# A change to a kernel

A Trainium2 kernel in raw Bass. Each change is traced through the code before it is run; then its result is given, and at the end why.

## The inputs

From the reference program:

~~~python
D_MODEL = 1024
BATCH = 1
SEQ = 256
DEPTH = 2
CHUNK = 64
MEM_LEN = 256
HEAD_GROUP = 64
A_WIDTH = 384
B_WIDTH = 320
C_WIDTH = 320
MIX_WIDTH = A_WIDTH + B_WIDTH + C_WIDTH
N_MIX_GROUPS = MIX_WIDTH // HEAD_GROUP
C_GROUPS = C_WIDTH // HEAD_GROUP
A_KERNEL = 31
B_KERNEL = 3
GMLP_BLOCK = 128
PROJ_WIDTH = 2 * A_WIDTH + 3 * B_WIDTH + 2 * C_WIDTH
X_HEADS = 4
X_HEAD_DIM = D_MODEL // X_HEADS
D_FF = 2816
N_EXPERTS = 8
TOP_K = 2
D_EXPERT = 3584
N_DENSE = (DEPTH + 1) // 2
N_MOE = DEPTH // 2
EPS = 1e-6
HEAD_DIM = 64
N_HEADS_A = 8
N_HEADS_B = 8
N_KV_HEADS_B = 2
DILATED_BRANCHES = ((128, 1), (512, 4), (2048, 16))
WINDOW_B = 128
REL_BUCKETS = 32
REL_MAX_DIST = 1024
N_REL_HEADS = N_HEADS_A + N_HEADS_B
D_ATTN_IN = (3 * N_HEADS_A + N_HEADS_B + 2 * N_KV_HEADS_B) * HEAD_DIM
D_ATTN_OUT = (N_HEADS_A + N_HEADS_B) * HEAD_DIM
RWKV_HEAD = 64
RWKV_HEADS = D_MODEL // RWKV_HEAD
DECAY_LORA = 64
AAA_LORA = 64
GATE_LORA = 128
D_FF_2 = 4 * D_MODEL
NORM_EPS = 1e-6
def setup_inputs(seed=0):
    out = dict(first_inputs(seed))
    for name, value in second_inputs(seed + 1).items():
        if name != "x":
            out[name + "_2"] = value
    return out
def setup_inputs(seed=0):
    import zlib
    import numpy as np
    out = dict(_drawn_inputs(seed))
    spreads = {}
    factors = {'ln_c_g': 3.19,
     'ln_c_b': 2.718,
     'norm_x_g': 7.948,
     'norm_mem_g': 3.091,
     'attn_sink_2': 8.0,
     'rk_gn_b_2': 5.81,
     'rk_w1_2': 2.864,
     'rk_w2_2': 3.247}
    for name, (base, spread) in spreads.items():
        noise = np.random.default_rng([zlib.crc32(name.encode()), seed]).standard_normal(out[name].shape)
        drawn = base * np.exp(spread * noise) if base else spread * noise
        out[name] = __import__('jax').numpy.asarray(drawn.astype(out[name].dtype))
    for name, factor in factors.items():
        out[name] = (out[name] * factor).astype(out[name].dtype)
    return out
~~~

## The kernel

This version passes the check below. Parts that the changes do not touch are left out, as marked.

~~~python
from contextlib import ExitStack
import numpy as np
import concourse.bass as bass
from concourse import mybir
from concourse.alu_op_type import AluOpType as ALU
F32 = mybir.dt.float32
I32 = mybir.dt.int32
U32 = mybir.dt.uint32
ACT = mybir.ActivationFunctionType
AX_X = mybir.AxisListType.X
P = 128
SEQ = 256
D = 1024
TT = SEQ // P
KC = D // P
EPS = 1e-6
GN_EPS = 64e-5
HEAD = 64
A_W, B_W, C_W = 384, 320, 320
# ... lines 20 to 31 left out
RING = 8
# ... lines 33 to 36 left out
E_DOWN = (2, 2, 2, 1)
# ... lines 38 to 41 left out
        self.sem, self.base = sem, 0
    def at(self, n):
        return self.base + n
    def over(self, n):
        self.base += n
class Chain:
    def __init__(self, eng, counter):
        self.eng, self.counter, self.n = eng, counter, 0
    def do(self, ins):
        ins.then_inc(self.counter.sem, 1)
        self.n += 1
        return self.n
    def wait(self, n=None):
        self.eng.wait_ge(self.counter.sem, self.counter.at(self.n if n is None else n))
    def link(self, ins):
        self.do(ins)
        self.wait()
class Weights:
    def __init__(self, ring, loaded, used):
        self.ring, self.loaded, self.used = ring, loaded, used
# ... lines 62 to 64 left out
class Run:
    def __init__(self, weights, first, pieces):
        self.w, self.first, self.pieces = weights, first, pieces
        self.issued = self.taken = 0
        self.value, self.used_at = {}, {}
    def place(self, u):
        src = self.pieces[u]
        _, a, b = src.shape
        return self.w.slot((self.first + u) % RING)[:, 0:a * b].rearrange("p (a b) -> p a b", a=a)
    def load_until(self, sp, n):
# ... lines 75 to 85 left out
        mm = pe.matmul(out[o:o + HEAD], left[:, o:o + HEAD], right, start=start, stop=stop)
# ... lines 87 to 92 left out
        self.into, self.out = self.kinds[:-1], self.kinds[-1:]
# ... lines 94 to 97 left out
    def load(self, sp, kinds, j, p, first=False):
        for k, src, done in kinds:
            if not first:
                sp.wait_ge(done.sem, done.at(j - 1))
            sp.dma_start(self.weights(k, p), src(j)).then_inc(self.m.mlp["loaded"][k][p].sem, 16)
# ... lines 103 to 108 left out
class Model:
    def __init__(self, nc, I, out, ctx):
        self.nc, self.I, self.out, self.ctx = nc, I, out, ctx
        self.n_tmp = 0
        self.named = {}
        sb, sem = self.sb, self.sem
        self.h = sb("h", [P, TT, D])
        self.xT = sb("xT", [P, KC, SEQ])
# ... lines 117 to 121 left out
        self.ps = ctx.enter_context(nc.psum_tensor("ps", [P, 8, 512], F32))
        self.piece_loaded = [ctx.enter_context(nc.semaphore(f"piece_loaded{i}")) for i in range(RING)]
        self.product_done = sem("product_done")
# ... lines 125 to 135 left out
        self.evac_dve = sem("evac_dve")
        self.evac_act = sem("evac_act")
        self.vec_step = sem("vec_step")
# ... lines 139 to 161 left out
    def tmp(self, ctx, name, shape, dt=F32):
        self.n_tmp += 1
        return self.sb(f"{name}_{self.n_tmp}", shape, dt, ctx)
# ... lines 165 to 167 left out
        sem = self.sem
        s = {n: sem(pre + n) for n in ("gate_done", "up_done", "down_done", "act_done", "hidden_ready")}
        s["loaded"] = [[sem(f"{pre}{kind}{p}_loaded") for p in range(2)] for kind in ("gate", "up", "down")]
        return s
    def load_gain(self, sp):
        sp.dma_start(self.gain_row[:], self.next_gain.broadcast_to([P, D])).then_inc(self.gain_loaded.sem, 16)
    def block(self):
        return self.nc.Block(no_gpsimd_drain=True)
    def col(self, name, c=0):
        t, r = self.col_at[name]
        return self.cols[:, t, r + c:r + c + 1]
    def constants(self):
# ... lines 180 to 207 left out
        with ExitStack() as ctx:
            raw = self.tmp(ctx, "raw", [P, 5, P])
# ... lines 210 to 215 left out
                def _(sp):
                    sp.dma_start(self.h[:], I["x"].rearrange("a (t p) d -> p (a t) d", p=P)).then_inc(x_loaded.sem, 16)
                    sp.wait_ge(step.sem, step.at(1))
                    for t, rows_of in enumerate(tables):
                        for r, n, wide, src in rows_of:
                            sp.dma_start(raw[r:r + n, t, 0:wide], src).then_inc(self.side_loaded.sem, 16)
                    self.run.load_until(sp, 3)
# ... lines 223 to 233 left out
                def _(pe):
                    pe.wait_ge(step.sem, step.at(4))
                    self.turn_scaled(pe, rows)
                    pe.wait_ge(self.side_loaded.sem, self.side_loaded.at(16 * loads))
                    for t in range(5):
                        last = pe.transpose(self.ps[:, 4 + t // 4, (t % 4) * P:(t % 4 + 1) * P], raw[:, t, :], self.ident[:])
                    last.then_inc(cols_turned.sem, 1)
                @block.scalar
                def _(act):
                    act.wait_ge(x_loaded.sem, x_loaded.at(16))
                    for t in range(TT):
                        self.square_rows(act, junk, self.h[:, t, :], stat, t)
                    act.wait_ge(cols_ready.sem, cols_ready.at(2))
                    self.take_turned_scalar(act, "norm_mix_g0", self.xT)
# ... lines 248 to 267 left out
    def keep_running(self, pe, n):
        for _ in range(n):
            pe.matmul(self.ps[:, 7, :].rearrange("p (a b) -> p a b", a=4), self.ident[:], self.cols[:, 0:4, :], start=True, stop=True)
# ... lines 271 to 294 left out
    def norm_turn(self, src, gain, dst, keep_rows=None, loads=None):
# ... lines 296 to 301 left out
                def _(sp):
                    if loads is not None:
                        loads(sp)
                    self.run.load_until(sp, self.run.taken + RING)
                @block.gpsimd
                def _(pool):
                    for t in range(TT):
                        self.rstd_of_rows(pool, stat, t)
                @block.tensor
                def _(pe):
                    self.keep_running(pe, 3)
                    self.turn_scaled(pe, rows)
                @block.scalar
                def _(act):
                    for t in range(TT):
                        self.square_rows(act, junk, src[:, t, :], stat, t)
                    self.take_turned_scalar(act, gain, dst)
                @block.vector
                def _(dve):
                    for t in range(TT):
                        dve.wait_ge(self.rstd_ready.sem, self.rstd_ready.at(t + 1))
                        dve.tensor_scalar(rows[:, t, :], src[:, t, :], stat[:, 2, t:t + 1], None, ALU.mult).then_inc(self.rows_scaled.sem, 1)
                    self.take_turned_vector(dve, gain, dst)
# ... lines 325 to 329 left out
    def close_and_norm(self, src, add, gain, dst):
        with ExitStack() as ctx:
# ... lines 332 to 337 left out
            with self.block() as block:
                @block.sync
                def _(sp):
                    self.run.load_until(sp, self.run.taken + RING)
                @block.gpsimd
                def _(pool):
                    for n in range(2 * TT):
                        self.rstd_of_rows(pool, stat, n)
                @block.tensor
                def _(pe):
                    self.keep_running(pe, 9 if add else 6)
                    self.turn_scaled(pe, rows)
# ... lines 350 to 358 left out
                def _(dve):
                    dve.wait_ge(self.gain_loaded.sem, self.gain_loaded.at(16))
                    for t in range(TT):
                        dve.wait_ge(self.rstd_ready.sem, self.rstd_ready.at(t + 1))
                        scale = stat[:, 2, t:t + 1]
# ... lines 364 to 381 left out
    def norm_beside(self, ctx, src, dst, gain, jobs, load=None, scaled_too=None):
# ... lines 383 to 386 left out
        def scale(c):
            return self.ones[:, 0:1] if gain is None else self.col(gain, c)
        def sync(sp):
            if load is not None:
                load(sp)
        def scalar_first(act):
            if load is not None:
                act.wait_ge(side.sem, side.at(16))
            for t in range(TT):
                self.square_rows(act, junk, src[:, t, :], stat, t)
        def gpsimd(pool):
            for t in range(TT):
                self.rstd_of_rows(pool, stat, t)
        def vector_first(dve, chain):
            for t in range(TT):
                dve.wait_ge(rstd.sem, rstd.at(t + 1))
                dve.tensor_scalar(rows[:, t, :], src[:, t, :], stat[:, 2, t:t + 1], None, ALU.mult).then_inc(scaled.sem, 1)
# ... lines 404 to 432 left out
    def products(self, jobs, extra=None, banks=8, by_vector=None, funcs=None, beside=None, scales=None):
        run = self.run
        first = run.taken
        pieces = sorted({j[0] for j in jobs})
# ... lines 437 to 450 left out
        chain = Chain(self.nc.vector, self.vec_step)
        with self.block() as block:
            @block.sync
            def _(sp):
                if "sync" in beside:
                    beside["sync"](sp)
                run.load_until(sp, first + len(pieces) + RING)
            @block.tensor
            def _(pe):
                seen = set()
                for n, (p, pairs, dst, add) in enumerate(jobs):
                    u = first + p
                    if p not in seen:
                        pe.wait_ge(self.piece_loaded[(run.first + u) % RING], run.value[u])
# ... lines 465 to 468 left out
                    here = run.place(u)
                    for i, (left, right) in enumerate(pairs):
                        mm = pe.matmul(bank(n, dst), left(here), right(here), start=(i == 0), stop=(i == len(pairs) - 1))
                    mm.then_inc(self.product_done.sem, 1)
# ... lines 473 to 477 left out
            def _(dve):
                if extra is not None:
                    extra(dve, chain)
                if "vector_first" in beside:
                    beside["vector_first"](dve, chain)
                for n, (p, pairs, dst, add) in enumerate(jobs):
                    if n not in vector:
                        continue
                    dve.wait_ge(self.product_done.sem, self.product_done.at(n + 1))
                    if add:
                        dve.tensor_tensor(dst, dst, bank(n, dst), ALU.add).then_inc(self.evac_dve.sem, 1)
                    elif n in scales:
                        dve.tensor_scalar(dst, bank(n, dst), scales[n], None, ALU.mult).then_inc(self.evac_dve.sem, 1)
                    else:
                        dve.tensor_copy(dst, bank(n, dst)).then_inc(self.evac_dve.sem, 1)
# ... lines 493 to 495 left out
            def _(act):
                if "scalar_first" in beside:
                    beside["scalar_first"](act)
                for n, (p, pairs, dst, add) in enumerate(jobs):
                    if n in vector:
                        continue
                    act.wait_ge(self.product_done.sem, self.product_done.at(n + 1))
                    act.activation(dst, bank(n, dst), funcs.get(n, ACT.Copy), scale=scales.get(n, 1.0)).then_inc(self.evac_act.sem, 1)
                if "scalar" in beside:
                    beside["scalar"](act)
        run.taken += len(pieces)
        self.vec_step.over(chain.n)
# ... lines 508 to 513 stand in the diff
        return self.named[name]
    def mixer_jobs(self, a_cols, b_cols, c_rows):
        jobs = []
        x = self.xT
        def turned_job(p, o, m, dst):
            jobs.append((p, [(lambda w, c=c: w[:, c, o:o + m], lambda w, c=c: x[:, c, :]) for c in range(KC)], dst, False))
        for p in range(3):
            for i in range(2):
                turned_job(p, i * P, P, a_cols[:, 2 * p + i, :])
        for p, (o, m) in enumerate(C_PIECES):
# ... lines 524 to 526 left out
        for n, part in enumerate(B_ORDER):
            for i, (o, m) in enumerate(B_TILES):
                turned_job(6 + 2 * n + i // 2, o if i < 2 else 0, m, b_cols[0:m, 3 * part + i, :])
        return jobs
    def add_rows(self, x, width, dst, add=True, extra=None, beside=None, banks=None):
        jobs = []
# ... lines 533 to 536 left out
        self.products(jobs, extra, banks=banks or (4 if beside else 8), beside=beside)
    def cols_jobs(self, x, p, n, dst, first):
        return [(p, [(lambda w, c=c, i=i: w[:, c, i * P:(i + 1) * P], lambda w, c=c: x[:, c, :]) for c in range(KC)],
                 dst[:, first + i, :], False) for i in range(n)]
    def hybrid_mixer(self, l, memory, memory_g, memory_rows=None):
        if l:
            self.norm_turn(self.h, f"norm_mix_g{l}", self.xT)
# ... lines 544 to 566 left out
    def mixer_middle(self, l, a_cols, b_cols, c_rows, y, ctx):
# ... lines 568 to 585 left out
        mixed, affine_ready = self.sig("gate_mixed"), self.sig("affine_ready")
        ps = self.ps
# ... lines 588 to 592 left out
        jobs = self.mixer_jobs(a_cols, b_cols, c_rows)
# ... lines 594 to 603 left out
        def tensor(pe, n):
# ... lines 605 to 615 left out
            if n == A_JOBS + C_JOBS + 6:
                pe.wait_ge(wsT_ready.sem, wsT_ready.at(1))
                for t in range(TT):
# ... lines 619 to 621 left out
                    last.then_inc(mixed.sem, 1)
# ... lines 623 to 632 left out
        def gpsimd(pool):
            for i in range(4):
                pool.wait_ge(v_ready.sem, v_ready.at(i + 1))
                pool.tensor_scalar(var[:, i:i + 1], mv[:, i, 1:2], EPS, 1.0, ALU.add, ALU.mult).then_inc(self.pool_step.sem, 1)
                pool.wait_ge(self.pool_step.sem, self.pool_step.at(i + 1))
                pool.tensor_tensor(rstd[:, i:i + 1], var[:, i:i + 1], self.neg_half[:, 0:1], ALU.pow).then_inc(var_ready.sem, 1)
        def vector(dve, chain):
# ... lines 640 to 644 left out
            for k in range(A_TAPS):
                for i in range(A_TILES):
# ... lines 647 to 649 left out
                    else:
                        chain.wait(chain.n - A_TILES + 1)
                        ins = dve.scalar_tensor_tensor(conv[:, i, :], gated[:, i, k:k + SEQ], w, conv[:, i, :], ALU.mult, ALU.add)
# ... lines 653 to 699 left out
        self.products(jobs, banks=BANKS, by_vector=by_vector, funcs=funcs,
                      beside={"sync": loads, "tensor": tensor, "scalar": scalar, "gpsimd": gpsimd, "vector": vector})
# ... lines 702 to 705 left out
    def group_norm_turn(self, y, gain, dst):
        G = D // HEAD
        squared, rstd_ready = self.sig("groups_squared"), self.sig("groups_rstd")
        with ExitStack() as ctx:
            sq = self.tmp(ctx, "sq", [P, TT, D])
# ... lines 711 to 713 left out
                def _(sp):
                    self.run.load_until(sp, self.run.taken + RING)
                @block.scalar
                def _(act):
                    for t in range(TT):
                        act.activation(sq[:, t, :], y[:, t, :], ACT.Square).then_inc(squared.sem, 1)
                    self.take_turned_scalar(act, gain, dst)
                @block.gpsimd
                def _(pool):
                    for t in range(TT):
                        pool.wait_ge(self.vec_step.sem, self.vec_step.at(t + 1))
                        pool.tensor_scalar(s[:, 1, t, :], s[:, 0, t, :], 1.0 / HEAD, EPS, ALU.mult, ALU.add).then_inc(self.pool_step.sem, 1)
                        pool.wait_ge(self.pool_step.sem, self.pool_step.at(t + 1))
                        pool.tensor_tensor(s[:, 2, t, :], s[:, 1, t, :], self.neg_half[:, 0:G], ALU.pow).then_inc(rstd_ready.sem, 1)
                @block.tensor
                def _(pe):
                    self.keep_running(pe, 4)
                    self.turn_scaled(pe, y)
# ... lines 732 to 747 left out
    def attend(self, heads, o_rows, scale, qT, kT, v, ahead):
        with ExitStack() as ctx:
# ... lines 750 to 764 left out
            with self.block() as block:
                @block.sync
                def _(sp):
                    self.run.load_until(sp, self.run.taken + RING)
                    ahead(sp)
                @block.tensor
                def _(pe):
                    def score(h):
                        if h >= 2:
                            pe.wait_ge(probs.sem, probs.at(per_tile * (h - 1)))
                        for t in range(TT):
                            pairs = list(zip(qT(h, t), kT(h)))
# ... lines 777 to 839 left out
    def attend_pairs(self, heads, oT, qT, kT, v, bias, sinks, first_sink, ahead):
        pairs = heads // 2
        with ExitStack() as ctx:
# ... lines 843 to 857 left out
            with self.block() as block:
                @block.sync
                def _(sp):
                    self.run.load_until(sp, self.run.taken + RING)
                    bias.load(sp, range(4, heads), bias_used)
                    self.load_gain(sp)
                    ahead(sp)
# ... lines 865 to 920 left out
                def _(dve):
                    def maximum(j):
# ... lines 923 to 935 left out
                        if j in with_sink:
                            chain.link(ins)
                            some = sinks[:, 2 * j - first_sink:2 * j - first_sink + 2].unsqueeze(2).to_broadcast([P, 2, TT])
                            ins = dve.tensor_tensor(of_pair(nms, j), of_pair(nm, j), some, ALU.add)
# ... lines 940 to 968 left out
    def turn_only(self, rows, dst, loads=None):
        with self.block() as block:
            @block.sync
            def _(sp):
                self.run.load_until(sp, self.run.taken + RING)
                if loads is not None:
                    loads(sp)
            @block.tensor
            def _(pe):
                for c in range(KC):
                    for t in range(TT):
                        last = pe.transpose(self.ps[:, c // 2, (c % 2) * SEQ + t * P:(c % 2) * SEQ + (t + 1) * P],
                                            rows[:, t, c * P:(c + 1) * P], self.ident[:])
                    last.then_inc(self.turned.sem, 1)
            @block.vector
            def _(dve):
                for b in range(0, KC // 2, 2):
                    dve.wait_ge(self.turned.sem, self.turned.at(2 * b + 2))
                    dve.tensor_copy(dst[:, 2 * b:2 * b + 2, :], self.ps[:, b, :].rearrange("p (a s) -> p a s", a=2))
            @block.scalar
            def _(act):
                for b in range(1, KC // 2, 2):
                    act.wait_ge(self.turned.sem, self.turned.at(2 * b + 2))
                    act.activation(dst[:, 2 * b:2 * b + 2, :], self.ps[:, b, :].rearrange("p (a s) -> p a s", a=2), ACT.Copy)
# ... lines 993 to 1018 left out
    def ffn(self, plan, next_run, early, dst, add, also=None):
        s = self.mlp
        n = plan.chunks
        pairs = (n - 2) // 2
        ps = self.ps
# ... lines 1024 to 1067 left out
                            pe.wait_ge(s["loaded"][k][p].sem, s["loaded"][k][p].at(16 * (arrived + 1)))
# ... lines 1069 to 1077 left out
                        pe.wait_ge(s["loaded"][2][p].sem, s["loaded"][2][p].at(16 * (arrived + 1)))
# ... lines 1079 to 1153 left out
            def _(sp):
                sp.dma_start(self.out.rearrange("a (t p) d -> p (a t) d", p=P), src[:]).then_inc(self.out_stored.sem, 16)
                sp.wait_ge(self.out_stored.sem, self.out_stored.at(16))
# ... lines 1157 to 1159 left out
        pieces = by_cols(w[:, 0:2 * A_W], 256)
# ... lines 1161 to 1181 left out
        first = sum(E_DOWN[:p])
# ... lines 1183 to 1215 left out
        self.run = next_run
    def route(self, ctx, router, table, items_e, items_v, n_items, slot_no):
        I, ps = self.I, self.ps
        V, K, E = VIRTUAL, MAX_ITEMS + 1, N_EXPERTS
        tmp = self.tmp
        before = tmp(ctx, "before", [P, P])
# ... lines 1222 to 1228 left out
        first, second, chosen, wts, rank = (tmp(ctx, n, [P, TT, E]) for n in ("first", "second", "chosen", "wts", "rank"))
        gap, ex, den, w1, w2 = (tmp(ctx, n, [P, TT, 1]) for n in ("gap", "ex", "den", "w1", "w2"))
# ... lines 1231 to 1236 left out
        chain = Chain(self.nc.vector, self.vec_step)
        with self.block() as block:
            @block.gpsimd
            def _(pool):
                pool.iota(slot_no[:], [[1, SLOTS]], base=0, channel_multiplier=0, allow_small_or_imprecise_dtypes=True)
                pool.iota(v_no[:], [[1, V]], base=0, channel_multiplier=0, allow_small_or_imprecise_dtypes=True)
                pool.iota(e_no[:], [[0, MAX_TILES], [1, E]], base=0, channel_multiplier=0, allow_small_or_imprecise_dtypes=True)
                pool.iota(k_no[:], [[1, K], [0, V]], base=0, channel_multiplier=0, allow_small_or_imprecise_dtypes=True)
                pool.affine_select(out=before[:], in_=self.ones[:], compare_op=ALU.is_gt, fill=0.0, base=0,
                                   pattern=[[1, P]], channel_multiplier=-1).then_inc(self.pool_done.sem, 1)
# ... lines 1247 to 1261 left out
            def _(act):
                act.wait_ge(gap_ready.sem, gap_ready.at(1))
                act.activation(ex[:], gap[:], ACT.Exp).then_inc(exp_ready.sem, 1)
            @block.vector
            def _(dve):
                tt, ts, stt, link = dve.tensor_tensor, dve.tensor_scalar, dve.scalar_tensor_tensor, chain.link
# ... lines 1268 to 1316 left out
    def expert_items(self, ctx, rows, table, items_e, items_v, n_items, slot_no, next_run):
        ps, s = self.ps, self.moe
        K, V, E = MAX_ITEMS, VIRTUAL, N_EXPERTS
        FB, LOW = E_WIDE // P, 4
        n, downs = E_CHUNKS, len(E_DOWN)
        tmp = self.tmp
# ... lines 1323 to 1347 left out
        loaded = [[x.sem for x in xs] for xs in self.expert_loaded]
# ... lines 1349 to 1352 left out
        with self.block() as block:
            @block.sync
            def _(sp):
                self.load_gain(sp)
                count = items(sp)
                def load(e, free, k):
# ... lines 1359 to 1363 left out
                    for p in range(downs):
                        first = sum(E_DOWN[:p])
# ... lines 1366 to 1514 left out
                def _(sp):
                    self.run.load_until(sp, self.run.taken + RING)
                @block.scalar
                def _(act):
                    for t in range(TT):
                        self.square_rows(act, junk, src[:, t, :], stat, t)
                @block.gpsimd
                def _(pool):
                    for t in range(TT):
                        self.rstd_of_rows(pool, stat, t)
# ... lines 1525 to 1537 left out
    def bias_rows(self, ctx):
        I = self.I
        H = 16
        self.bias_line = self.nc.dram_tensor("bias_line", [H, DIST], F32)
        self.bias_many = self.nc.dram_tensor("bias_many", [H, P, DIST], F32)
        loaded, done = self.sig("bias_parts_loaded"), self.sig("bias_made")
# ... lines 1544 to 1549 left out
        def sync(sp):
            sp.dma_start(table[:], I["rel_table_2"]).then_inc(loaded.sem, 16)
            sp.dma_start(of_bucket[:], I["bucket_of_distance"]).then_inc(loaded.sem, 16)
            sp.dma_start(mask[:], I["distance_mask"]).then_inc(loaded.sem, 16)
# ... lines 1554 to 1566 left out
    def attention_mixer(self, u, ahead):
        I = self.I
        HA, HB = 8, 8
        with ExitStack() as ctx:
# ... lines 1571 to 1575 left out
            bias = Bias(self, self.tmp(ctx, "bias", [P, 4, TT, SEQ]), HA + HB)
# ... lines 1577 to 1628 left out
        self.add_rows(self.xT, 256, u, add=False)
    def second_plan(self, l, base):
        I = self.I
        g, _, d = self.ffn_sources(I["mlp_w1_2"][l], None, I["mlp_w2_2"][l])
        return Plan(self, I["mlp_w1_2"].shape[2] // CHUNK, g, None, d, base)
class Bias:
    def __init__(self, model, ring, heads):
        self.m, self.ring, self.heads = model, ring, heads
        self.loaded = [model.sig(f"bias_loaded{i}") for i in range(4)]
    def load(self, sp, heads, used=None):
        for h in heads:
            if h >= 4:
                sp.wait_ge(used.sem, used.at(h - 3))
            for t in range(TT):
                src = bass.AP(self.m.bias_many.ap().tensor, h * P * DIST + (SEQ - 1) - t * P, [[DIST - 1, P], [1, SEQ]])
                sp.dma_start(self.ring[:, h % 4, t, :], src).then_inc(self.loaded[h % 4].sem, 16)
    def wait(self, eng, h):
        s = self.loaded[h % 4]
        eng.wait_ge(s.sem, s.at(16 * TT * (h // 4 + 1)))
    def tile(self, h):
        return self.ring[:, h % 4]
    def over(self):
        for s in self.loaded:
            s.over(16 * TT * self.heads // 4)
# ... lines 1653 to 1681 left out
class Rwkv:
    def __init__(self, model, ctx):
        self.m = m = model
        tmp = m.tmp
        self.r, self.k = tmp(ctx, "r", [P, KC, SEQ]), tmp(ctx, "k", [P, KC, SEQ])
        self.v = tmp(ctx, "v", [P, TT, D])
        self.g_low = tmp(ctx, "g_low", [P, 2, SEQ])
# ... lines 1689 to 1693 left out
        self.S0 = [tmp(ctx, "S0", [P, 2, HEAD]) for _ in range(2)]
        self.gn_eps = tmp(ctx, "gn_eps", [P, 4])
        self.cleared = model.sig("rwkv_state_cleared")
    def place_low(self, ctx):
        tmp = self.m.tmp
        self.w1, self.a1 = tmp(ctx, "w1", [P, KC, 2, HEAD]), tmp(ctx, "a1", [P, KC, 2, HEAD])
        self.g1 = tmp(ctx, "g1", [P, KC, 2, P])
        self.w2, self.a2 = tmp(ctx, "w2", [P, D]), tmp(ctx, "a2", [P, D])
        self.into = tmp(ctx, "into_heads", [P, KC, D // HEAD])
        self.outof = tmp(ctx, "out_of_heads", [D // HEAD, D])
        self.loaded = self.m.sig("rwkv_tables_loaded")
    def loads(self, sp):
        I, n = self.m.I, 0
        def load(dst, src):
            sp.dma_start(dst, src).then_inc(self.loaded.sem, 16)
        for d in range(2):
            for dst, name in ((self.w1, "rk_w1_2"), (self.a1, "rk_a1_2"), (self.g1, "rk_g1_2")):
                load(dst[:, :, d, :], I[name][0, d].rearrange("(c p) l -> p c l", p=P))
        for dst, name in ((self.w2, "rk_w2_2"), (self.a2, "rk_a2_2")):
            load(dst[:], I[name][0].rearrange("d l n -> (d l) n"))
        load(self.into[:], I["rows_of_heads"])
        load(self.outof[:], I["heads_of_rows"])
        load(self.keep[:], I["kept_places"].rearrange("d p n -> p d n"))
        load(self.level[:], I["level_places"].rearrange("d p n -> p d n"))
        load(self.same[:], I["same_head"])
        load(self.eyes[:], I["identities"])
        for n, name in enumerate(("rk_gn_w_2", "rk_gn_b_2")):
            load(self.gn[:, n, :], I[name][0:1, :].broadcast_to([P, D]))
    LOADS = 16
    def project(self):
        m = self.m
        nc, x = m.nc, m.xT
        with ExitStack() as inner:
            tmp = m.tmp
# ... lines 1728 to 1733 stand in the diff
                        chain.do(dve.scalar_tensor_tensor(dst[:, c, :], dp[:, c, :], m.col(f"mu_prev{n}", c), x[:, c, :], ALU.mult, ALU.add))
                    for c in range(KC):
# ... lines 1736 to 1784 stand in the diff
            def _(pe):
# ... lines 1786 to 1791 stand in the diff
                    if n >= 6:
                        pe.wait_ge(taken.sem, taken.at(n - 5))
                    h = slice(d * HEAD, (d + 1) * HEAD)
# ... lines 1795 to 1800 stand in the diff
                    d, c = n // KC, n % KC
                    act.wait_ge(done.sem, done.at(n + 1))
                    act.activation(dst[d][:, c, :], ps[:, 2 + n % 6, 0:SEQ], ACT.Sigmoid, bias=m.col(f"{bias}{d}", c)).then_inc(taken.sem, 1)
            @block.vector
            def _(dve):
                extra(dve, chain)
        m.vec_step.over(chain.n)
        low_done.over(1)
# ... lines 1809 to 1871 stand in the diff
        I, ps = m.I, m.ps
        tmp, sig = m.tmp, m.sig
        r, k, kk, v, g_low = self.r, self.k, m.xT, self.v, self.g_low
        keep, level, same, gn, S0, gn_eps = self.keep, self.level, self.same, self.gn, self.S0, self.gn_eps
        eyes = self.eyes
        head_of = same[:].rearrange("p (h e) -> p h e", h=2)[:, :, 0]
        g2 = tmp(ctx, "g2", [P, 2, P])
        S, X, Y = (tmp(ctx, n, [P, TT, P]) for n in "SXY")
        MT = tmp(ctx, "MT", [P, 4])
        eK, eR, eB = (tmp(ctx, n, [P, TT, P]) for n in ("eK", "eR", "eB"))
# ... lines 1882 to 1888 left out
        GM = [tmp(ctx, "GM", [P, 4, 4, P]) for _ in range(2)]
# ... lines 1890 to 1925 left out
        pairs = D // P
        def wait(eng, n, i, k):
            eng.wait_ge(q[n].sem, i * N[n] + k)
# ... lines 1929 to 1934 left out
        with m.block() as block:
# ... lines 1936 to 1956 left out
            def _(act):
                def begin(j):
                    for d in range(2):
                        act.activation(XX(j, d)[:].rearrange("p n k e -> p (n k) e"), eyes[:].unsqueeze(1).to_broadcast([P, 8, HEAD]), ACT.Copy).then_inc(q["x_begun"].sem, 1)
# ... lines 1961 to 1967 left out
                def exps_second(j, d):
                    act.activation(eR[:], (Y if d else X)[:], ACT.Exp, scale=KAPPA if d else -KAPPA)
                    act.activation(eB[:], (Y if d else X)[:], ACT.Exp, scale=-KAPPA if d else KAPPA)
                    act.activation(ends(j, d), MT[:], ACT.Exp, scale=-KAPPA).then_inc(q["exps_ready"].sem, 1)
                def take_m1(j, d):
                    wait(act, "m1_done", j, d + 1)
                    act.activation(M1[d][:].rearrange("p (t h) k e -> p h t (k e)", h=2), ps[:, A(d):B(d) + 1, 0:4 * HEAD].rearrange("p h (t x) -> p h t x", t=TT),
                                   ACT.Copy).then_inc(q["m1_ready"].sem, 1)
                def take_half(i, k, d):
                    wait(act, "half_done", i, 2 * (k - 1) + d + 1)
                    act.activation(Pb[d][:].rearrange("p a b -> p (a b)"), ps[:, A(d), 0:4 * HEAD], ACT.Copy).then_inc(q["half_ready"].sem, 1)
# ... lines 1979 to 1981 left out
                def take_gates(i, d):
# ... lines 1983 to 1985 left out
                    act.activation(gb(i, d)[:], ps[:, G(d), 0:SUMS + 4], ACT.Copy).then_inc(q["gates_ready"].sem, 1)
# ... lines 1987 to 1992 left out
                def take_right(i, s, d):
                    wait(act, "right_done", i, 2 * s + d + 1)
                    f = half(d)
                    act.activation(rhs[d][f, s].rearrange("p a b -> p (a b)"), ps[f, G(d), RIGHT:RIGHT + P], ACT.Copy).then_inc(q["right_ready"].sem, 1)
# ... lines 1997 to 2068 left out
            def _(pe):
# ... lines 2070 to 2117 left out
                def right_sides(i, s, d):
# ... lines 2119 to 2123 left out
                    for hh in range(2):
                        at = RIGHT + hh * HEAD
                        left = GM[d][:, 2 * t + hh, 2, :]
# ... lines 2127 to 2242 left out
            def _(dve):
                tt, ts, stt = dve.tensor_tensor, dve.tensor_scalar, dve.scalar_tensor_tensor
                class Steps:
                    def __init__(self, name, j):
                        self.name, self.j, self.n = name, j, 0
                    def do(self, ins):
                        self.n += 1
                        ins.then_inc(q[self.name].sem, 1)
                    def link(self, ins=None):
                        if ins is not None:
                            self.do(ins)
                        wait(dve, self.name, self.j, self.n)
                def begin_step():
                    dve.sem_inc(step_begun.sem, 1)
                def factors(j, first=False):
                    s = Steps("factor_step", j)
                    do, link = s.do, s.link
                    kc, kkc, rc = (z[:, j, :].rearrange("p (t s) -> p t s", t=TT) for z in (k, kk, r))
                    for d in range(2):
                        sg = self.sig_w[d][:, j, :].rearrange("p (t s) -> p t s", t=TT)
                        rate = self.rate[d][:, j, :].rearrange("p (t s) -> p t s", t=TT)
# ... lines 2264 to 2293 left out
                def output(j):
                    s = Steps("output_step", j)
                    link = s.link
# ... lines 2297 to 2409 left out
        m.run = layers[0]
# ... lines 2411 to 2479 left out
~~~

## The check

Each version is built for the chip and then run in the instruction-level simulator with its race detector on. The run must end, and the outputs must be finite and agree with the reference within bounds. A version can fail by a data race, a semaphore race, a deadlock, NaN or inf, wrong values, a read of memory that it has not written, or a refusal by the build. The simulator fills memory that was never written with NaN and refuses most reads of bytes that still belong to an earlier tile.

## Change 1, to the kernel above

~~~diff
--- before.py
+++ after.py
@@ -508,6 +508,53 @@
         self.product_done.over(len(jobs))
         self.evac_dve.over(count[True])
         self.evac_act.over(count[False])
+    def products_together(self, jobs, ready, sync=None, tensor_first=None, vector_first=None, scalar_first=None):
+        run = self.run
+        first, pieces = run.taken, sorted({j[0] for j in jobs})
+        assert len(jobs) == 8 and pieces == list(range(len(pieces)))
+        for n, j in enumerate(jobs):
+            run.used_at[first + j[0]] = self.product_done.at(n + 1)
+        chain = Chain(self.nc.vector, self.vec_step)
+        with self.block() as block:
+            @block.sync
+            def _(sp):
+                if sync is not None:
+                    sync(sp)
+                run.load_until(sp, first + len(pieces) + RING)
+            @block.tensor
+            def _(pe):
+                if tensor_first is not None:
+                    tensor_first(pe)
+                for p in pieces:
+                    u = first + p
+                    pe.wait_ge(self.piece_loaded[(run.first + u) % RING], run.value[u])
+                for c in range(KC):
+                    ready(pe, c)
+                    for n, (p, pairs, dst, add) in enumerate(jobs):
+                        left, right = pairs[c]
+                        here = run.place(first + p)
+                        mm = pe.matmul(self.ps[:, n, 0:SEQ], left(here), right(here), start=(c == 0), stop=(c == KC - 1))
+                        if c == KC - 1:
+                            mm.then_inc(self.product_done.sem, 1)
+            @block.vector
+            def _(dve):
+                if vector_first is not None:
+                    vector_first(dve, chain)
+                for n in range(0, 8, 2):
+                    dve.wait_ge(self.product_done.sem, self.product_done.at(n + 1))
+                    dve.tensor_copy(jobs[n][2], self.ps[:, n, 0:SEQ]).then_inc(self.evac_dve.sem, 1)
+            @block.scalar
+            def _(act):
+                if scalar_first is not None:
+                    scalar_first(act)
+                for n in range(1, 8, 2):
+                    act.wait_ge(self.product_done.sem, self.product_done.at(n + 1))
+                    act.activation(jobs[n][2], self.ps[:, n, 0:SEQ], ACT.Copy).then_inc(self.evac_act.sem, 1)
+        run.taken += len(pieces)
+        self.vec_step.over(chain.n)
+        self.product_done.over(8)
+        self.evac_dve.over(4)
+        self.evac_act.over(4)
     def sig(self, name):
         if name not in self.named:
             self.named[name] = self.sem(name)
@@ -1728,6 +1775,7 @@
             dp, dn = tmp(inner, "dp", [P, KC, SEQ]), tmp(inner, "dn", [P, KC, SEQ])
             mixed = [tmp(inner, f"mixed{i}", [P, KC, SEQ]) for i in range(2)]
             w_low, a_low = tmp(inner, "w_low", [P, SEQ]), tmp(inner, "a_low", [P, SEQ])
+            scale = tmp(inner, "scale", [D // HEAD, SEQ])
             def mixing(n, dst):
                 def steps(dve, chain):
                     for c in range(KC):
@@ -1736,49 +1784,51 @@
                         chain.wait(chain.n - KC + 1)
                         chain.do(dve.scalar_tensor_tensor(dst[:, c, :], dn[:, c, :], m.col(f"mu_next{n}", c), dst[:, c, :], ALU.mult, ALU.add))
                 return steps
-            chain = Chain(nc.vector, m.vec_step)
-            with m.block() as block:
-                @block.sync
-                def _(sp):
-                    m.load_gain(sp)
-                    sp.wait_ge(self.loaded.sem, self.loaded.at(16 * self.LOADS))
-                @block.gpsimd
-                def _(pool):
-                    for d in range(2):
-                        pool.memset(self.S0[d][:], 0.0)
-                    pool.memset(self.gn_eps[:], GN_EPS).then_inc(self.cleared.sem, 1)
-                @block.tensor
-                def _(pe):
-                    m.keep_running(pe, 10)
-                @block.vector
-                def _(dve):
-                    for a, b in ((0, KC // 2), (KC // 2, KC)):
-                        chain.do(dve.tensor_tensor(dp[:, a:b, 1:SEQ], x[:, a:b, 0:SEQ - 1], x[:, a:b, 1:SEQ], ALU.subtract))
-                        chain.do(dve.tensor_scalar(dp[:, a:b, 0:1], x[:, a:b, 0:1], -1.0, None, ALU.mult))
-                        chain.do(dve.tensor_tensor(dn[:, a:b, 0:SEQ - 1], x[:, a:b, 1:SEQ], x[:, a:b, 0:SEQ - 1], ALU.subtract))
-                        chain.do(dve.tensor_scalar(dn[:, a:b, SEQ - 1:SEQ], x[:, a:b, SEQ - 1:SEQ], -1.0, None, ALU.mult))
-                    chain.wait()
-                    mixing(0, mixed[0])(dve, chain)
-            m.vec_step.over(chain.n)
+            mixed_at = {}
+            def first_mixing(dve, chain):
+                apart_at = {}
+                for c in range(KC + 1):
+                    if c < KC:
+                        chain.do(dve.tensor_tensor(dp[:, c, 1:SEQ], x[:, c, 0:SEQ - 1], x[:, c, 1:SEQ], ALU.subtract))
+                        chain.do(dve.tensor_scalar(dp[:, c, 0:1], x[:, c, 0:1], -1.0, None, ALU.mult))
+                        chain.do(dve.tensor_tensor(dn[:, c, 0:SEQ - 1], x[:, c, 1:SEQ], x[:, c, 0:SEQ - 1], ALU.subtract))
+                        apart_at[c] = chain.do(dve.tensor_scalar(dn[:, c, SEQ - 1:SEQ], x[:, c, SEQ - 1:SEQ], -1.0, None, ALU.mult))
+                    if c:
+                        b, to = c - 1, mixed[0][:, c - 1, :]
+                        chain.wait(apart_at[b])
+                        chain.do(dve.scalar_tensor_tensor(to, dp[:, b, :], m.col("mu_prev0", b), x[:, b, :], ALU.mult, ALU.add))
+                        chain.wait()
+                        mixed_at[b] = chain.do(dve.scalar_tensor_tensor(to, dn[:, b, :], m.col("mu_next0", b), to, ALU.mult, ALU.add))
+                mixing(2, mixed[1])(dve, chain)
+            for c in range(KC):
+                mixed_at[c] = 4 * min(c + 2, KC) + 2 * c + 2
+            def mixed_ready(pe, c):
+                pe.wait_ge(m.vec_step.sem, m.vec_step.at(mixed_at[c]))
+            def at_the_start(sp):
+                m.load_gain(sp)
+                sp.wait_ge(self.loaded.sem, self.loaded.at(16 * self.LOADS))
+            jobs = []
+            for p in range(4):
+                jobs += m.cols_jobs(mixed[0], p, 2, self.r, 2 * p)
+            m.products_together(jobs, mixed_ready, sync=at_the_start, tensor_first=lambda pe: m.keep_running(pe, 2), vector_first=first_mixing)
             self.loaded.over(16 * self.LOADS)
             def cols_products(src, dst, extra):
                 jobs = []
                 for p in range(4):
                     jobs += m.cols_jobs(src, p, 2, dst, 2 * p)
                 m.products(jobs, extra)
-            cols_products(mixed[0], self.r, mixing(2, mixed[1]))
             cols_products(mixed[1], self.k, mixing(3, mixed[0]))
             m.add_rows(mixed[0], 256, self.v, add=False, extra=mixing(1, mixed[1]))
             self.sig_w = [m.ring[:, s, :].rearrange("p (c s) -> p c s", c=KC) for s in (7, 0)]
             self.rate = [m.ring[:, s, :].rearrange("p (c s) -> p c s", c=KC) for s in (1, 2)]
-            self.low_rank(mixed[1], self.w1, w_low, ACT.Tanh, self.w2, "w0", self.sig_w, mixing(4, mixed[0]))
+            self.low_rank(mixed[1], self.w1, w_low, ACT.Tanh, self.w2, "w0", self.sig_w, mixing(4, mixed[0]), squares=self.rate[0])
             self.low_rank(mixed[0], self.a1, a_low, ACT.Copy, self.a2, "a0", self.rate, mixing(5, mixed[1]))
-            self.gate_low(mixed[1], self.g1, self.g_low)
-        self.normed_keys(self.k, m.xT)
-    def low_rank(self, x, w1, low, func, w2, bias, dst, extra):
+            self.gates_and_keys(mixed[1], self.g1, self.g_low, self.k, scale, m.xT)
+    def low_rank(self, x, w1, low, func, w2, bias, dst, extra, squares=None):
         m = self.m
         ps = m.ps
         low_done, low_ready, done, taken = (m.sig(n) for n in ("low_done", "low_ready", "rank_done", "rank_taken"))
+        squared, summed = m.sig("keys_squared"), m.sig("keys_summed")
         chain = Chain(m.nc.vector, m.vec_step)
         with m.block() as block:
             @block.tensor
@@ -1786,6 +1836,11 @@
                 for c in range(KC):
                     mm = pe.matmul(ps[:, 0, 0:SEQ], w1[:, c].rearrange("p d l -> p (d l)"), x[:, c, :], start=(c == 0), stop=(c == KC - 1))
                 mm.then_inc(low_done.sem, 1)
+                if squares is not None:
+                    for c in range(KC):
+                        pe.wait_ge(squared.sem, squared.at(c + 1))
+                        mm = pe.matmul(ps[0:D // HEAD, 1, 0:SEQ], self.into[:, c, :], squares[:, c, :], start=(c == 0), stop=(c == KC - 1))
+                    mm.then_inc(summed.sem, 1)
                 pe.wait_ge(low_ready.sem, low_ready.at(1))
                 for n in range(2 * KC):
                     d, c = n // KC, n % KC
@@ -1795,6 +1850,9 @@
                     pe.matmul(ps[:, 2 + n % 6, 0:SEQ], w2[h, c * P:(c + 1) * P], low[h, :], start=True, stop=True).then_inc(done.sem, 1)
             @block.scalar
             def _(act):
+                if squares is not None:
+                    for c in range(KC):
+                        act.activation(squares[:, c, :], self.k[:, c, :], ACT.Square, scale=m.col("k_k", c)).then_inc(squared.sem, 1)
                 act.wait_ge(low_done.sem, low_done.at(1))
                 act.activation(low[:], ps[:, 0, 0:SEQ], func).then_inc(low_ready.sem, 1)
                 for n in range(2 * KC):
@@ -1809,63 +1867,42 @@
         low_ready.over(1)
         done.over(2 * KC)
         taken.over(2 * KC)
-    def gate_low(self, x, g1, low):
+    def gates_and_keys(self, x, g1, low, k, scale, kk):
         m = self.m
-        done = m.sig("gate_low_done")
+        ps = m.ps
+        H, SPREAD = D // HEAD, 5
+        done, squared, summed, rooted, inverted, spread, taken = (
+            m.sig(n) for n in ("gate_low_done", "keys_squared", "keys_summed", "keys_rooted", "keys_inverted", "keys_spread", "keys_taken"))
+        chain = Chain(m.nc.vector, m.vec_step)
         with m.block() as block:
             @block.tensor
             def _(pe):
                 for d in range(2):
                     for c in range(KC):
-                        mm = pe.matmul(m.ps[:, d, 0:SEQ], g1[:, c, d, :], x[:, c, :], start=(c == 0), stop=(c == KC - 1))
+                        mm = pe.matmul(ps[:, 2 * d, 0:SEQ], g1[:, c, d, :], x[:, c, :], start=(c == 0), stop=(c == KC - 1))
                     mm.then_inc(done.sem, 1)
+                pe.wait_ge(inverted.sem, inverted.at(1))
+                for c in range(KC):
+                    if c >= SPREAD:
+                        pe.wait_ge(taken.sem, taken.at(c - SPREAD + 1))
+                    pe.matmul(ps[:, 3 + c % SPREAD, 0:SEQ], self.outof[:, c * P:(c + 1) * P], scale[:], start=True, stop=True).then_inc(spread.sem, 1)
             @block.scalar
             def _(act):
+                act.wait_ge(summed.sem, summed.at(1))
+                act.activation(scale[:], ps[0:H, 1, 0:SEQ], ACT.Sqrt).then_inc(rooted.sem, 1)
                 for d in range(2):
                     act.wait_ge(done.sem, done.at(d + 1))
-                    act.activation(low[:, d, :], m.ps[:, d, 0:SEQ], ACT.Sigmoid)
-        done.over(2)
-    def normed_keys(self, k, kk):
-        m = self.m
-        ps = m.ps
-        H = D // HEAD
-        raw, squared, summed, rooted, inverted, spread = (
-            m.sig(n) for n in ("keys_raw", "keys_squared", "keys_summed", "keys_rooted", "keys_inverted", "keys_spread"))
-        chain = Chain(m.nc.vector, m.vec_step)
-        with ExitStack() as ctx:
-            sq = m.tmp(ctx, "sq", [P, KC, SEQ])
-            scale = m.tmp(ctx, "scale", [H, SEQ])
-            into, outof = self.into, self.outof
-            with m.block() as block:
-                @block.tensor
-                def _(pe):
-                    for c in range(KC):
-                        pe.wait_ge(squared.sem, squared.at(c + 1))
-                        mm = pe.matmul(ps[0:H, 0, 0:SEQ], into[:, c, :], sq[:, c, :], start=(c == 0), stop=(c == KC - 1))
-                    mm.then_inc(summed.sem, 1)
-                    pe.wait_ge(inverted.sem, inverted.at(1))
-                    for c in range(KC):
-                        pe.matmul(ps[:, c, 0:SEQ], outof[:, c * P:(c + 1) * P], scale[:], start=True, stop=True).then_inc(spread.sem, 1)
-                @block.scalar
-                def _(act):
-                    for c in range(KC):
-                        act.wait_ge(raw.sem, raw.at(c + 1))
-                        act.activation(sq[:, c, :], kk[:, c, :], ACT.Square).then_inc(squared.sem, 1)
-                    act.wait_ge(summed.sem, summed.at(1))
-                    act.activation(scale[:], ps[0:H, 0, 0:SEQ], ACT.Sqrt).then_inc(rooted.sem, 1)
-                @block.vector
-                def _(dve):
-                    for c in range(KC):
-                        dve.tensor_scalar(kk[:, c, :], k[:, c, :], m.col("k_k", c), None, ALU.mult).then_inc(raw.sem, 1)
-                    dve.wait_ge(rooted.sem, rooted.at(1))
-                    chain.link(dve.tensor_scalar(scale[:], scale[:], 1e-12, None, ALU.max))
-                    dve.reciprocal(scale[:], scale[:]).then_inc(inverted.sem, 1)
-                    dve.wait_ge(squared.sem, squared.at(KC))
-                    for c in range(KC):
-                        dve.wait_ge(spread.sem, spread.at(c + 1))
-                        dve.tensor_tensor(kk[:, c, :], kk[:, c, :], ps[:, c, 0:SEQ], ALU.mult)
+                    act.activation(low[:, d, :], ps[:, 2 * d, 0:SEQ], ACT.Sigmoid)
+            @block.vector
+            def _(dve):
+                dve.wait_ge(rooted.sem, rooted.at(1))
+                chain.link(dve.tensor_scalar(scale[:], scale[:], 1e-12, None, ALU.max))
+                dve.reciprocal(scale[:], scale[:]).then_inc(inverted.sem, 1)
+                for c in range(KC):
+                    dve.wait_ge(spread.sem, spread.at(c + 1))
+                    dve.scalar_tensor_tensor(kk[:, c, :], k[:, c, :], m.col("k_k", c), ps[:, 3 + c % SPREAD, 0:SEQ], ALU.mult, ALU.mult).then_inc(taken.sem, 1)
         m.vec_step.over(chain.n)
-        for s, n in ((raw, KC), (squared, KC), (summed, 1), (rooted, 1), (inverted, 1), (spread, KC)):
+        for s, n in ((done, 2), (squared, KC), (summed, 1), (rooted, 1), (inverted, 1), (spread, KC), (taken, KC)):
             s.over(n)
     def chunks(self, ctx, y):
         m = self.m
~~~

### Trace

1. Inventory, in diff order.
 - `products_together` is new: 8 jobs with c outermost, banks 0 to 7, waits on `piece_loaded` and `vec_step`, increments of `product_done`, `evac_dve` and `evac_act`.
 - `scale` [16, SEQ] moves into `inner`.
 - The opening block of `project` goes: its gain load, tables wait, Pool memsets of `S0` and `gn_eps`, `cleared` increment, keep-running matmuls, and dp/dn/mixing work. `first_mixing`, `mixed_ready` and `at_the_start` replace it.
 - The first `cols_products` becomes `products_together`.
 - `low_rank` gains `squares=self.rate[0]`, sums in bank 1, and `keys_squared`/`keys_summed`.
 - `gate_low` and `normed_keys` become `gates_and_keys`: gates in banks 0 and 2, spread in banks 3 to 7, a new `keys_taken`.

2. Does `mixed_at[c] = 4 * min(c + 2, KC) + 2 * c + 2` match the increments? Iterations c=0 and c=1 each do four steps, reaching 8, then b=0 takes 9 and 10. The formula gives 8+0+2 = 10. Iteration c=2 reaches 14, then b=1 takes 15 and 16; formula 12+2+2 = 16. For b=6: 32 steps for dp/dn plus 14 for mixing is 46; formula 32+12+2 = 46. For b=7: 48 on both sides. Exact.

3. Are DVE reads after writes covered in `first_mixing`? `chain.wait(apart_at[b])` covers the four dp/dn steps of b, and `chain.wait()` sits between the two updates of `to`. `mixing(2, mixed[1])` starts after a wait at 47, which is past every dp/dn write (the last is step 46). Its second loop waits `chain.n - KC + 1`, meaning the first update of the same column. Sound.

4. PE in `products_together`: four pieces, two jobs each, so n runs 0 to 7 and each bank holds one open group. Sharing a bank would be the `has_written` hazard of the Trainium skill's PSUM page; here c=0 starts each bank once and c=7 ends it. `keep_running` writes bank 7 earlier on the same engine, and the skill says matmuls complete in program order. DVE reads even banks after `product_done` n+1 and ACT reads odd ones likewise; by then PE never returns to bank n. Bank conflicts close.

5. Can this block stall on itself? PE needs four pieces first and vec_step up to 48. DVE does all mixing before evacuating, and neither waits on PE. SP first waits for the tables, whose DMAs were sent earlier, then loads. Loads reusing these pieces' slots depend on `used_at` = `product_done.at(n + 1)`, with the later n overwriting the earlier: piece 0 at 2, piece 3 at 8. PE already waited for all four, and reloads come after use. The `over` calls, 8, 4 and 4, match the counts. No cycle.

6. `squares`: ACT writes `self.rate[0]` (ring slot 1) from `self.k`, finished in an earlier block. In the ring, beside the squares, the first `low_rank` writes only `sig_w` (slots 7 and 0), and the second writes `rate` after the block boundary. PE waits `squared.at(c + 1)` and writes ps[0:16, 1]. Banks used for rank products are 2 to 7, and `low` uses bank 0, so bank 1 survives both low-rank calls. `self.into` is waited for by SP in the preceding first block. `keys_squared` stands at 8 and `keys_summed` at 1 until `gates_and_keys` moves the bases. The second call, with `squares=None`, increments neither. Sound.

7. `gates_and_keys`: ACT waits `summed`, writes `scale` from bank 1, and `rooted` releases DVE. DVE clamps with `chain.link`, then takes the reciprocal, and `inverted` releases PE. Spread c uses bank 3 + c % 5: c=0 bank 3, c=4 bank 7, c=5 bank 3 after `taken.at(1)`, c=7 bank 5 after `taken.at(3)`. Gates go to banks 0 and 2. The DVE operation reads one PSUM tensor, one SBUF tensor and a column scalar, which the skill permits. `kk` is `m.xT`, last read by `mixing(5, ...)` in the block before. All counts passed to `over` match.

8. What leaves with the removed opening block? Its Pool body was `pool.memset(self.S0[d][:], 0.0)` for d=0 and 1, then `pool.memset(self.gn_eps[:], GN_EPS).then_inc(self.cleared.sem, 1)`. `products_together` has no `@block.gpsimd`, takes no Pool callback, and the call passes only `sync`, `tensor_first` and `vector_first`. None of `low_rank`, `gates_and_keys` or the later `cols_products` carries Pool work. So `cleared` gets no increment in any printed new line, and the two S0 tiles and `gn_eps` lose their memsets.

9. Are they still used? `self.cleared = model.sig("rwkv_state_cleared")` remains in the constructor. `chunks` still binds `S0, gn_eps = self.S0, self.gn_eps`, and its text after that is unaltered by the diff. The lines waiting on `cleared` are left out. A named signal with exactly one producer has purpose only through a consumer, and Blocks for state and gn_eps lie in `chunks`. If it waits `self.cleared.at(1)`, the semaphore stays at 0 and that engine never advances; others in the block then starve through the `q` counters. If no wait existed, the first read of S0 would meet unwritten bytes.

10. Space: `scale` adds SEQ × 4 = 1 KiB per partition to `inner`, and the 8 KiB `sq` disappears. The total cannot be formed.

11. Weighing: the pipelining, counts and banks hold. The lost Pool initialisation is certain on every schedule. A wait on `cleared` stands before any read of S0 in the order such a signal implies, so the forecast is a stop at that wait, with an unwritten read as the alternative if the hidden lines place no wait.

Verdict before the run: it deadlocks (chance of passing: 4 in 100).

### Result

The version deadlocked.

~~~text
DeadlockException: Deadlock detected!
simulate(): machine quiescent with 70 timeline(s) still parked — deadlock:
  core 0 I-11974: parked on SemWait { wait: SyncWait { sync_type: semaphore, id: 205, ant_name: Some("rwkv_state_cleared"), wait_mode: sem_ge_imm, wait_value: Some(1), wait_reg: None }, receive_overhead_ns: 7 }
  core 0 I-7547: parked on SemWait { wait: SyncWait { sync_type: semaphore, id: 233, ant_name: Some("rwkv_gates_done"), wait_mode: sem_ge_imm, wait_value: Some(2), wait_reg: None }, receive_overhead_ns: 0 }
[cut]
~~~

## Trying a fix

Steps 8 and 9 found it: I-11974 is parked on `rwkv_state_cleared` for 1, the increment of the removed `gn_eps` memset. The `rwkv_gates_done` wait for 2 at I-7547 is likely starvation behind it. The first block gets its Pool body back.

~~~diff
--- before.py
+++ after.py
@@ -509,5 +509,5 @@
         self.evac_dve.over(count[True])
         self.evac_act.over(count[False])
-    def products_together(self, jobs, ready, sync=None, tensor_first=None, vector_first=None, scalar_first=None):
+    def products_together(self, jobs, ready, sync=None, tensor_first=None, vector_first=None, scalar_first=None, gpsimd=None):
         run = self.run
         first, pieces = run.taken, sorted({j[0] for j in jobs})
@@ -522,4 +522,8 @@
                     sync(sp)
                 run.load_until(sp, first + len(pieces) + RING)
+            @block.gpsimd
+            def _(pool):
+                if gpsimd is not None:
+                    gpsimd(pool)
             @block.tensor
             def _(pe):
@@ -1805,4 +1809,8 @@
             def mixed_ready(pe, c):
                 pe.wait_ge(m.vec_step.sem, m.vec_step.at(mixed_at[c]))
+            def clear_state(pool):
+                for d in range(2):
+                    pool.memset(self.S0[d][:], 0.0)
+                pool.memset(self.gn_eps[:], GN_EPS).then_inc(self.cleared.sem, 1)
             def at_the_start(sp):
                 m.load_gain(sp)
@@ -1811,5 +1819,5 @@
             for p in range(4):
                 jobs += m.cols_jobs(mixed[0], p, 2, self.r, 2 * p)
-            m.products_together(jobs, mixed_ready, sync=at_the_start, tensor_first=lambda pe: m.keep_running(pe, 2), vector_first=first_mixing)
+            m.products_together(jobs, mixed_ready, sync=at_the_start, tensor_first=lambda pe: m.keep_running(pe, 2), vector_first=first_mixing, gpsimd=clear_state)
             self.loaded.over(16 * self.LOADS)
             def cols_products(src, dst, extra):
~~~

The three memsets and the single increment return in the first block of `project`, where they stood before, so the wait for 1 is met and `S0` and `gn_eps` are written. Pool waits on nothing, and no tile or semaphore is added. The remaining risk is a fault that the stop hid: wrong values from the reworked keys, or a hidden use of the moved PSUM banks. The trace's counts make that unlikely. Chance of passing: 90 in 100.

The patched version passed the check.

The pass confirms that the missing Pool body was the fault, and the check meets no later one behind the stop; the patched version was not run on a chip. The patch cures it: the data gets its memsets back along with the signal. No wait is added and no part of the change is given up. The message does not show which block waits, so calling `rwkv_gates_done` starvation rests on left-out lines, as the try's "likely" says.

## Why change 1 failed

The deciding rule comes from the code and the message: a wait for at least 1 needs an increment, and none remains. Before the change, one Pool body carried both the writes and the signal, with the increment on its last memset. A chip would hang too (not run), since the Trainium skill, under "Debugging Trainium Hangs", names unsatisfiable semaphore waits as a cause of hangs.

The trace in hindsight. The forecast was right. Steps 8 and 9 decided it: the removed Pool body had no successor, yet `cleared` was still named.

Step 3 is false in "the last is step 46". The last column's four dp/dn steps are 41 to 44; 45 and 46 are mixing updates. The wait at 47 still covers them.

Step 5 is false where it says that neither the mixing nor the evacuation on DVE waits on PE: each evacuation waits for `product_done`, which PE increments. Its finding of no cycle between PE and DVE still holds, since all that PE waits for on DVE is mixing steps, which come before the evacuation. It also relied on left-out `load_until` lines.

Step 9 inferred the waiting line from left-out code; the message confirms the wait, but not that it stands in `chunks`.

The patched version keeps the new banks, counts and use of `squares`, and its pass settles those doubts for the simulator only. The unwritten read of `S0` that step 9 named as the alternative is absent there, because `clear_state` writes both tiles.

To carry over. When a change dissolves a block and rebuilds its work through a helper, list every engine body of the old block and match each write and `then_inc` to a new home, or show that nothing still needs it. A body for an engine that the helper has no slot for can be lost silently.
